# A change to a kernel

A Trainium2 kernel in raw Bass. Each change is traced through the code before it is run; then its result is given, and at the end why.

## The inputs

From the reference program:

~~~python
D_MODEL = 2048
BATCH = 1
SEQ = 256
DEPTH = 2
DIFF_HEADS = 8
DIFF_QK_DIM = 64
DIFF_V_DIM = 128
DIFF_WIDTH = DIFF_HEADS * DIFF_V_DIM
MLA_HEADS = 8
MLA_Q_RANK = 512
MLA_KV_RANK = 512
MLA_NOPE_DIM = 128
MLA_ROPE_DIM = 64
MLA_V_DIM = 128
MLA_WIDTH = MLA_HEADS * MLA_V_DIM
MIX_WIDTH = DIFF_WIDTH + MLA_WIDTH
IN_SIZES = (
    DIFF_HEADS * 2 * DIFF_QK_DIM,
    DIFF_HEADS * 2 * DIFF_QK_DIM,
    DIFF_WIDTH,
    DIFF_WIDTH,
    MLA_Q_RANK,
    MLA_KV_RANK,
    MLA_ROPE_DIM,
    MLA_WIDTH,
)
IN_WIDTH = sum(IN_SIZES)
ROPE_THETA = 10000.0
NUM_BUCKETS = 32
MAX_DISTANCE = 128
BLOCK_Q = 128
EPS = 1e-6
NEG_INF = -1e30
DEPTH_2 = 1
SSM_HEAD_DIM = 64
SSM_HEADS = D_MODEL // SSM_HEAD_DIM
D_SSM = SSM_HEADS * SSM_HEAD_DIM
SSM_GROUPS = 8
HEADS_PER_GROUP = SSM_HEADS // SSM_GROUPS
D_STATE = 128
CONV_WIDTH = 4
SSD_CHUNK = 128
D_XBC = D_SSM + 2 * SSM_GROUPS * D_STATE
ATT_HEAD_DIM = 128
ATT_HEADS = D_MODEL // ATT_HEAD_DIM
D_ATT = ATT_HEADS * ATT_HEAD_DIM
def setup_inputs(seed=0):
    out = dict(first_inputs(seed))
    for name, value in second_inputs(seed + 1).items():
        if name != "x":
            out[name + "_2"] = value
    return out
def setup_inputs(seed=0):
    import zlib
    import numpy as np
    out = dict(_drawn_inputs(seed))
    spreads = {}
    factors = {'diff_subln_g': 5.012, 'mla_q_norm_g': 8.0, 'mla_kv_norm_g': 8.0, 'conv_b_2': 5.491}
    for name, (base, spread) in spreads.items():
        noise = np.random.default_rng([zlib.crc32(name.encode()), seed]).standard_normal(out[name].shape)
        drawn = base * np.exp(spread * noise) if base else spread * noise
        out[name] = __import__('jax').numpy.asarray(drawn.astype(out[name].dtype))
    for name, factor in factors.items():
        out[name] = (out[name] * factor).astype(out[name].dtype)
    return out
~~~

## The kernel

This version passes the check below. Parts that the changes do not touch are left out, as marked.

~~~python
import itertools
import math
from contextlib import ExitStack
import concourse.bass as bass
from concourse import mybir
F32 = mybir.dt.float32
F32R = mybir.dt.float32r
ALU = mybir.AluOpType
ACT = mybir.ActivationFunctionType
P = 128
D = 2048
S = 256
T = S // P
DEPTH = 2
UNIT = 512
KC = 2
CHUNK = KC * UNIT
RING = 4
KT = D // P
# ... lines 20 to 23 left out
MH, NOPE, ROPE, MV = 8, 128, 64, 128
# ... lines 25 to 28 left out
SH, SG, HPG, SN = 32, 8, 4, 128
# ... lines 30 to 35 left out
C_G, C_QG, C_KVG, C_SUB, C_LAM, C_INIT = 0, 16, 20, 24, 152, 408
C_N = 410
B_PRE, B_MLP, B_SSM, B_CW, B_CB, B_DTB, B_AL, B_DS = 0, 16, 32, 48, 176, 208, 240, 272
B_N = 304
ROWS = ((0, P, P), (P, 3 * P, 0))
def unit_order():
# ... lines 42 to 58 left out
    yield from ((("o_ssm", i), UC) for i in range(4))
    yield ("up", 0), UC
    for g in range(1, GROUPS):
        yield ("up", g), UC
        yield from ((("down", g - 1, i), GT // KC) for i in range(4))
    yield from ((("down", GROUPS - 1, i), GT // KC) for i in range(4))
UNITS = {}
N_CHUNKS = 0
# ... lines 67 to 75 stand in the diff
    for key, n in sizes:
        out[key] = at
        at += n
# ... lines 79 to 93 left out
def build(nc, x, layer_c, w_in, w_uq, w_ukv, w_out, rel_table, block_c, rows_c, w_in_2,
          w_out_2, w_up, w_down, c_ident, c_tri, c_mask, c_bucket, c_rope, out):
    with ExitStack() as ctx:
        def sb(name, shape, dt=F32):
            return ctx.enter_context(nc.sbuf_tensor(name, shape, dt))
        def sem(name):
            return ctx.enter_context(nc.semaphore(name))
        pe, act, dve, pool, sp = nc.tensor, nc.scalar, nc.vector, nc.gpsimd, nc.sync
# ... lines 102 to 109 stand in the diff
        ident = sb("ident", [P, P])
        tri = sb("tri", [P, P])
        ones = sb("ones", [P, P])
        masks = sb("masks", [P, 2, S])
        minus_half = sb("minus_half", [P, 1])
        lc = sb("lc", [P, C_N])
        bc = sb("bc", [P, B_N])
        rope = sb("rope", [P, T, 2, ROPE])
        ARENA = 21 * 1024
        arena = sb("arena", [P, ARENA])
        stat = sb("stat", [P, 128])
        def cut(at, *shape):
            n = math.prod(shape)
            assert at + n <= ARENA, (at, n)
            ap = arena[:, at:at + n]
            if len(shape) == 2:
                return ap.rearrange("p (a b) -> p a b", b=shape[1])
            if len(shape) == 3:
                return ap.rearrange("p (a b c) -> p a b c", b=shape[1], c=shape[2])
# ... lines 129 to 136 stand in the diff
            sem(n) for n in ("ld_x", "ld_table", "ld_const", "ld_layer", "ld_bias"))
        ld_gain, vec_out, stored = sem("ld_gain"), sem("vec_out"), sem("stored")
        rounded, split, used = sem("rounded"), sem("split"), sem("used")
        evac_a, evac_v = sem("evac_a"), sem("evac_v")
        turned, turned_hi, turned_lo = sem("turned"), sem("turned_hi"), sem("turned_lo")
        squares, meaned, powered, diagonal = (
            sem("squares"), sem("meaned"), sem("powered"), sem("diagonal"))
        act_step, dve_step = sem("act_step"), sem("dve_step")
        consts_set, bias_made, bias_act, bias_dve = (
            sem("consts_set"), sem("bias_made"), sem("bias_act"), sem("bias_dve"))
        lam_in, lam_exp = sem("lam_in"), sem("lam_exp")
        scored, maxed, exped, weighed, p_turned, p_copied, applied = (
            sem(n) for n in ("scored", "maxed", "exped", "weighed", "p_turned", "p_copied", "applied"))
        o_squared, finished, out_turned, moved_hi, moved_lo = (
            sem(n) for n in ("o_squared", "finished", "out_turned", "moved_hi", "moved_lo"))
        gate_a, gate_ready = sem("gate_a"), sem("gate_ready")
        kr_turned, kr_back, roped, rope_turned, rope_act, rope_dve = (
            sem(n) for n in ("kr_turned", "kr_back", "roped", "rope_turned", "rope_act", "rope_dve"))
        dt_turned, dt_step, dt_exp, dt_ready, dt_summed, dt_sums_out = (
            sem(n) for n in ("dt_turned", "dt_step", "dt_exp", "dt_ready", "dt_summed", "dt_sums_out"))
        xs_turned, xs_copied, z_gate = sem("xs_turned"), sem("xs_copied"), sem("z_gate")
        cb_made, rows_made, decayed, scan_exp, masked, scan_x, scan_y, y_made = (
# ... lines 159 to 165 stand in the diff
        vec = cut(1024, DH, 512)
        bias = cut(19456, DH, S)
        diags = cut(18176, 4, P)
# ... lines 169 to 172 left out
        kr = cut(13 * 1024 + 256, T, ROPE)
        krd = cut(13 * 1024 + 512, T, 2 * ROPE)
        kr_f = cut(13 * 1024 + 768, S)
# ... lines 176 to 187 left out
        qkT2 = cut(4 * 1024, 32, S)
# ... lines 189 to 191 left out
        dt_f = cut(16896, S)
# ... lines 193 to 196 left out
        dA = cut(A + 4 * n2, T, SH)
        acs = cut(A + 5 * n2, 3, SH)
        aneg = cut(A + 7 * n2, SH)
        xbc = cut(4 * 1024, 32, S)
# ... lines 201 to 203 left out
        dec = cut(G + 1024, HPG, 3 * P)
        xdt = cut(G + 2560, T, HPG, HD)
        yb = cut(G + 3072, T, HPG * HD)
# ... lines 207 to 213 stand in the diff
        ss2 = stat[:, 8:10]
        r1, r_keep, r2 = stat[:, 40:42], stat[:, 42:44], stat[:, 44:46]
        def head_stats(e, maps):
# ... lines 217 to 223 left out
        size, landed_at, slot_sum = [CHUNK] * N_CHUNKS, [0] * N_CHUNKS, [0] * RING
        for key, (_, c0, n) in UNITS.items():
# ... lines 226 to 230 left out
        def sp_program():
# ... lines 232 to 234 left out
            def slot_free(c):
                if c >= RING:
                    sp.wait_ge(split, c - RING + 1)
            def load(c, src, n, k):
                slot_free(c)
                dst = raw[:, c % RING, 0:k * n].rearrange("p (k n) -> p k n", k=k)
                sp.dma_start(dst, src.rearrange("(k p) n -> p k n", p=P)).then_inc(landed[c % RING], 32)
            def unit(key, w, col):
                _, c0, n = UNITS[key]
                for j in range(n):
                    load(c0 + j, w[j * KC * P:(j + 1) * KC * P, col:col + UNIT], UNIT, KC)
            def low_rank(key, w, c_at, c_n, h0, hn):
                _, c0, n = UNITS[key]
                for j in range(n):
                    s = (c0 + j) % RING
                    slot_free(c0 + j)
                    for k in range(KC):
                        dst = raw[:, s, k * UNIT:(k + 1) * UNIT].rearrange("p (h c) -> p h c", h=hn)
                        r0 = (j * KC + k) * P
                        sp.dma_start(dst, w[r0:r0 + P, h0:h0 + hn, c_at:c_at + c_n]).then_inc(landed[s], 16)
            for l in range(DEPTH):
# ... lines 256 to 260 left out
                c0 = UNITS["kr", l][1]
# ... lines 262 to 292 left out
            for i in range(4):
                unit(("o_ssm", i), w_out_2[0:D, :], i * UNIT)
            def down(g):
                for i in range(4):
                    unit(("down", g, i), w_down[g * UNIT:(g + 1) * UNIT, :], i * UNIT)
            unit(("up", 0), w_up, 0)
            for g in range(1, GROUPS):
                unit(("up", g), w_up, g * UNIT)
                down(g - 1)
            down(GROUPS - 1)
# ... lines 303 to 315 stand in the diff
                    for kk in range(KC):
                        k = j * KC + kk
# ... lines 318 to 324 stand in the diff
                            pe.matmul(o, wh, al, start=False, stop=False, skip_group_check=True)
# ... lines 326 to 334 stand in the diff
                    for kk in range(KC):
                        k = j * KC + kk
                        wh, wl = w_hi[:, s, kk * UNIT:(kk + 1) * UNIT], w_lo[:, s, kk * UNIT:(kk + 1) * UNIT]
# ... lines 338 to 359 stand in the diff
                    ins.then_inc(used, 1)
            def turn(phase, kp, src, bank, before, scaled=True):
# ... lines 362 to 364 left out
                for kk in range(2):
                    for t in range(T):
                        k = 2 * kp + kk
                        o = pa[:, bank, kk * S + t * P:kk * S + (t + 1) * P]
# ... lines 369 to 409 left out
            for l in range(DEPTH):
# ... lines 411 to 426 left out
                pe.wait_ge(evac_a, OUT_A["kr", l])
                pe.wait_ge(evac_v, OUT_V["kr", l])
# ... lines 429 to 465 left out
                def latent_hook(j):
                    if j == 0:
                        pe.wait_ge(evac_v, OUT_V["kr", l])
# ... lines 469 to 503 left out
                pe.wait_ge(evac_a, OUT_A["vb", l, 1])
                pe.wait_ge(evac_v, OUT_V["vb", l, 1])
# ... lines 506 to 534 left out
                row_unit(("o_mla", l, 0), a_hi, a_lo, 8, o_mla_hook)
                for i in range(1, 4):
                    row_unit(("o_mla", l, i), a_hi, a_lo, 8)
# ... lines 538 to 542 left out
            have_turned("pre", 0)
            def pre_hook(j):
                if j + 3 < UC:
# ... lines 546 to 554 stand in the diff
            pe.wait_ge(evac_v, OUT_V["v2", 3])
            def dil_score(h):
                g = head_no("dil", 0, h)
                pe.wait_ge(maxed, g)
                q, k = qkT2[:, h, :], qkT2[:, AH + h, :]
                pe.matmul(pa[:, 0, 0:P], q[:, 0:P], k[:, 0:P], start=True, stop=True)
                pe.matmul(pa[:, 0, P:3 * P], q[:, P:S], k[:, 0:S], start=True, stop=True).then_inc(scored, 1)
            def dil_slot(slot):
                for h, (score_at, turn_at, apply_at) in enumerate(DIL_AT):
# ... lines 564 to 574 left out
            pe.wait_ge(evac_v, OUT_V["dt",])
# ... lines 576 to 580 left out
            def turn_x(i):
                b = i % 2
                pe.wait_ge(evac_a, OUT_A["conv", i // 2])
# ... lines 584 to 613 left out
            def scan_score(g):
                b_g, c_g = xbc[:, 16 + g, :], xbc[:, 24 + g, :]
                if g == 0:
                    pe.wait_ge(evac_a, OUT_A["conv", 7])
# ... lines 618 to 661 left out
            for i in range(1, 4):
                row_unit(("o_ssm", i), a_hi, a_lo)
# ... lines 664 to 667 left out
            def mlp_hook(j):
# ... lines 669 to 671 left out
                    have_turned("mlp", j + 1)
            def down(g):
                b = g % 2
# ... lines 675 to 683 stand in the diff
            n_step = 0
            def step(ins):
                nonlocal n_step
                n_step += 1
                ins.then_inc(act_step, 1)
                act.wait_ge(act_step, n_step)
            def no_hook(j):
                pass
            def round_chunk(c):
                if c >= N_CHUNKS:
                    return
                s = c % RING
                act.wait_ge(landed[s], landed_at[c])
                if c >= RING:
# ... lines 698 to 721 stand in the diff
                if gain is None:
                    act.copy(a_hi[:, a0 + 2 * kp:a0 + 2 * kp + 2, :],
                             pa[:, bank, :].rearrange("p (k s) -> p k s", k=2)).then_inc(turned_hi, 1)
                    return
                for kk in range(2):
                    k = 2 * kp + kk
                    ins = act.activation(a_hi[:, a0 + k, :], pa[:, bank, kk * S:(kk + 1) * S], ACT.Copy,
                                         scale=gain[:, k:k + 1])
                ins.then_inc(turned_hi, 1)
            def square(dst, src, total):
                return act.activation(dst, src, ACT.Square, accum_out=total)
            def exp_step(g, e, maps, scores):
                _, neg, den, _ = head_stats(e, maps)
# ... lines 735 to 741 left out
            def p_copy(g):
# ... lines 743 to 745 left out
                act.copy(pt_s, pa[:, 2, 0:3 * P]).then_inc(p_copied, 1)
            def move_hi(g, ot, dst):
                act.wait_ge(out_turned, g + 1)
                act.copy(dst, ot).then_inc(moved_hi, 1)
            diff_ot, mla_ot, tail_ot = pa[:, 3, S:2 * S], pa[:, 1, 0:S], pa[:, 2, 0:S]
            for dst, src in ((bucket[0:33, :], c_bucket), (table[0:32, :], rel_table)):
                act.dma_start(dst, src).then_inc(ld_table, 16)
            for dst, src in ((tri[:, :], c_tri), (masks[:, :, :], c_mask), (bc[:, :], block_c),
                             (rope[:, :, :, :], c_rope)):
                act.dma_start(dst, src).then_inc(ld_const, 16)
            for h in range(0, DH, 2):
                act.wait_ge(bias_made, h + 1)
                act.copy(vec[:, h, :], pa[:, h % 4, :]).then_inc(bias_act, 1)
# ... lines 759 to 765 left out
            for l in range(DEPTH):
# ... lines 767 to 782 left out
                act.wait_ge(evac_v, OUT_V["va_za", l, 3])
                act.wait_ge(evac_a, OUT_A["va_za", l, 3])
# ... lines 785 to 810 left out
                act.wait_ge(evac_a, OUT_A["c", l, 1])
# ... lines 812 to 818 left out
                def latent_hook(j):
                    if j == 0:
                        act.wait_ge(kr_turned, l + 1)
                        act.copy(kr, pa[:, 3, 0:T * ROPE].rearrange("p (t c) -> p t c", t=T)).then_inc(kr_back, 1)
# ... lines 823 to 829 left out
                def rope_out():
                    act.wait_ge(rope_turned, l + 1)
                    act.copy(qrT[:, 0:2, :], pa[:, 0, :].rearrange("p (a s) -> p a s", a=2))
                    act.copy(krT, pa[:, 2, 0:S]).then_inc(rope_act, 1)
# ... lines 834 to 838 left out
                act.wait_ge(evac_v, OUT_V["zb", l, 1])
                act.wait_ge(evac_a, OUT_A["zb", l, 1])
# ... lines 841 to 856 left out
                for i in range(4):
                    unit(("o_mla", l, i), none_out, lambda j: mla_slot(16 + j) if i == 0 else None, late=i == 3)
                    c = slice(i * UNIT, (i + 1) * UNIT)
                    act.wait_ge(evac_v, OUT_V["o_mla", l, i])
# ... lines 861 to 868 left out
            pre_col = bc[:, B_PRE:B_PRE + KT]
            for kp in range(3):
                turn_hi("pre", kp, kp % 2, pre_col)
            def pre_hook(j):
# ... lines 873 to 879 stand in the diff
                for h, (score_at, turn_at, apply_at) in enumerate(DIL_AT):
                    g = head_no("dil", 0, h)
# ... lines 882 to 887 left out
            unit(("dt",), none_out, late=True)
            act.wait_ge(dt_step, 3)
            act.activation(aneg, bc[:, B_AL:B_AL + SH], ACT.Exp)
            act.activation(v1, v1, ACT.Exp).then_inc(dt_exp, 1)
            act.wait_ge(evac_a, OUT_A["z2", 3])
            act.wait_ge(evac_v, OUT_V["z2", 3])
# ... lines 894 to 896 left out
            def conv_slot(slot):
                if slot % 2 == 0 and 2 <= slot <= 16:
                    i = (slot - 2) // 2
                    act.wait_ge(xs_turned, i + 1)
                    act.copy(xs[:, :, 2 * P * i:2 * P * (i + 1)],
                             pa[:, i % 2, :].rearrange("p (t c) -> p t c", t=T)).then_inc(xs_copied, 1)
                if slot >= 24:
# ... lines 904 to 910 stand in the diff
                unit(("conv", i), silu_out, lambda j: conv_slot(UC * (i - 4) + j) if i >= 4 else None)
            def scan_slot(slot):
                for g, (score_at, apply_at) in enumerate(SCAN_AT):
                    if slot == apply_at:
                        act.wait_ge(y_gated, g + 1)
                        for t in range(T):
                            ins = square(ysq, yb[:, t, :], stat[:, 28 + t:29 + t])
                            if t == 0:
                                step(ins)
# ... lines 920 to 932 left out
            for i in range(4):
                unit(("o_ssm", i), none_out, ssm_hook if i == 0 else no_hook, late=i == 3)
                c = slice(i * UNIT, (i + 1) * UNIT)
                act.wait_ge(evac_v, OUT_V["o_ssm", i])
# ... lines 937 to 943 left out
            mlp_col = bc[:, B_MLP:B_MLP + KT]
            for kp in range(4):
                turn_hi("mlp", kp, kp, mlp_col)
            def mlp_hook(j):
                if j + 4 < UC:
# ... lines 949 to 968 stand in the diff
                    unit(("down", g, i), none_out)
            up(0)
            for g in range(1, GROUPS):
                up(g)
                down(g - 1)
            down(GROUPS - 1)
            act.wait_ge(evac_v, OUT_V["down", GROUPS - 1, 3])
# ... lines 976 to 981 left out
        def dve_program():
            n_step = n_mean = 0
            def step(ins):
                nonlocal n_step
                n_step += 1
                ins.then_inc(dve_step, 1)
                dve.wait_ge(dve_step, n_step)
            def no_hook(j):
                pass
            def split_chunk(c):
                if c >= N_CHUNKS:
                    return
                s = c % RING
                dve.wait_ge(rounded, c + 1)
# ... lines 996 to 1023 stand in the diff
                if gain is None:
                    hi = a_hi[:, a0 + 2 * kp:a0 + 2 * kp + 2, :]
                    dve.tensor_tensor(a_lo[:, a0 + 2 * kp:a0 + 2 * kp + 2, :],
                                      pa[:, bank, :].rearrange("p (k s) -> p k s", k=2), hi.bitcast(F32),
                                      ALU.subtract).then_inc(turned_lo, 1)
                    return
                for kk in range(2):
                    k = 2 * kp + kk
                    ins = dve.scalar_tensor_tensor(a_lo[:, a0 + k, :], pa[:, bank, kk * S:(kk + 1) * S],
                                                   gain[:, k:k + 1], a_hi[:, a0 + k, :].bitcast(F32),
                                                   ALU.mult, ALU.subtract)
                ins.then_inc(turned_lo, 1)
            def power(ss, width):
                nonlocal n_mean
                n_mean += 1
                dve.tensor_scalar(ss, ss, 1.0 / width, EPS, ALU.mult, ALU.add).then_inc(meaned, 1)
# ... lines 1040 to 1050 left out
            def max_step(g, e, maps, scores, mask, scale, busy):
                mx, neg, _, _ = head_stats(e, maps)
# ... lines 1053 to 1062 left out
            def reciprocal_step(g, e, maps):
                _, _, den, rec = head_stats(e, maps)
                dve.wait_ge(exped, g + 1)
                step(dve.reciprocal(rec, den))
            def move_lo(g, ot, lo, hi):
                dve.wait_ge(moved_hi, g + 1)
                dve.tensor_tensor(lo, ot, hi.bitcast(F32), ALU.subtract).then_inc(moved_lo, 1)
# ... lines 1070 to 1083 left out
            for l in range(DEPTH):
                dve.wait_ge(ld_layer, 16 * (l + 1))
                for i in range(2):
                    at = C_LAM + 128 * i
# ... lines 1088 to 1091 left out
                step(dve.tensor_tensor(stat[:, 62:63], stat[:, 61:62], stat[:, 60:61], ALU.subtract))
                dve.tensor_tensor(stat[:, 62:63], stat[:, 62:63], lc[:, C_INIT:C_INIT + 1], ALU.subtract)
                g_col = lc[:, C_G:C_G + KT]
# ... lines 1095 to 1099 left out
                for i in range(4):
                    unit(("qk", l, i), cols_out(qkT[:, 4 * i + 2:4 * i + 4, :]), qk_hook if i == 0 else no_hook)
                if l == 0:
                    dve.wait_ge(ld_bias, 16)
# ... lines 1104 to 1111 stand in the diff
                    za = tok[:, t, 1024:2048].rearrange("p (h v) -> p h v", h=DH)
                    gain = lc[:, C_SUB:C_SUB + DV].unsqueeze(1).to_broadcast([P, DH, DV])
                    ins = dve.scalar_tensor_tensor(za, za, lc[:, C_INIT + 1:C_INIT + 2], gain, ALU.mult, ALU.mult)
                step(ins)
                def diff_slot(slot):
                    for h, (score_at, turn_at, apply_at, move_at) in enumerate(DIFF_AT):
                        g = head_no("diff", l, h)
                        if slot == score_at:
                            max_step(g, 0, 2, sc[0], bias[:, h, :], DQK ** -0.5, g - 1)
                            reciprocal_step(g, 0, 2)
                            *_, rec = head_stats(0, 2)
# ... lines 1123 to 1150 left out
                dve.wait_ge(evac_v, OUT_V["c", l, 1])
# ... lines 1152 to 1171 left out
                dve.wait_ge(evac_a, OUT_A["uq_rope", l])
                dve.wait_ge(evac_v, OUT_V["uq_rope", l])
# ... lines 1174 to 1225 left out
                for i in range(4):
                    unit(("o_mla", l, i), add_out(xres, i), lambda j: mla_slot(16 + j) if i == 0 else None,
                         late=i == 3)
                    if l == DEPTH - 1:
# ... lines 1230 to 1232 left out
                        dve.wait_ge(evac_v, OUT_V["o_mla", l, i])
# ... lines 1234 to 1243 left out
            for _ in range(2):
                step(dve.tensor_tensor(ss2, ss2, r_keep, ALU.mult))
            power(ss2, D)
            step(dve.tensor_tensor(r1, r_keep, r2, ALU.mult))
            make_diags(2)
            pre_col = bc[:, B_PRE:B_PRE + KT]
            for kp in range(3):
                turn_lo("pre", kp, kp % 2, pre_col)
            def pre_hook(j):
                if j + 3 < UC:
                    turn_lo("pre", j + 3, (j + 3) % 2, pre_col)
                if j == UC - 1:
# ... lines 1256 to 1262 stand in the diff
                for h, (score_at, turn_at, apply_at) in enumerate(DIL_AT):
                    g = head_no("dil", 0, h)
                    if slot == score_at:
                        max_step(g, h % 2, 1, sc2[h % 2], masks[:, 1, :], AD ** -0.5, g - 2 if h else g - 1)
                        reciprocal_step(g, h % 2, 1)
                    if slot == apply_at:
                        dve.wait_ge(applied, g + 1)
                        *_, rec = head_stats(h % 2, 1)
                        o = pa[:, 3, 0:2 * P].rearrange("p (t v) -> p t v", t=2)
                        for t in range(T):
                            ins = dve.tensor_scalar(v2t[:, t, h * AD:(h + 1) * AD], o[:, t, :], rec[:, t:t + 1], None,
                                                    ALU.mult)
# ... lines 1275 to 1282 stand in the diff
                n_dt += 1
                ins.then_inc(dt_step, 1)
                dve.wait_ge(dt_step, n_dt)
            unit(("dt",), dt_out, late=True)
            dve.wait_ge(dt_turned, 1)
            step(dve.tensor_copy(dt, pa[:, 3, 0:T * SH].rearrange("p (t c) -> p t c", t=T)))
            dt_chain(dve.tensor_tensor(dt, dt, bc[:, B_DTB:B_DTB + SH].unsqueeze(1).to_broadcast([P, T, SH]),
                                       ALU.add))
# ... lines 1291 to 1304 left out
            dve.scalar_tensor_tensor(dA, dt, -1.0, aneg.unsqueeze(1).to_broadcast([P, T, SH]), ALU.mult,
                                     ALU.mult).then_inc(dt_ready, 1)
            def dt_sums():
                dve.wait_ge(dt_summed, 1)
                dve.tensor_copy(acs[:, 0, :], pa[:, 3, 0:SH])
                step(dve.tensor_copy(acs[:, 2, :], pa[:, 3, SH:2 * SH]))
                dve.tensor_tensor(acs[:, 1, :], acs[:, 0, :], pa[:, 3, 2 * SH:3 * SH],
                                  ALU.subtract).then_inc(dt_sums_out, 1)
            def conv_slot(slot):
                if slot == 19:
                    dt_sums()
# ... lines 1316 to 1326 stand in the diff
                        step(ins)
                        for f in range(4):
# ... lines 1329 to 1335 stand in the diff
            def scan_slot(slot):
                for g, (score_at, apply_at) in enumerate(SCAN_AT):
                    if slot == apply_at:
                        dve.wait_ge(scan_y, g + 1)
                        dve.tensor_tensor(yb, yb, pa[:, 3, :].rearrange("p (t c) -> p t c", t=T),
                                          ALU.add).then_inc(y_made, 1)
# ... lines 1342 to 1351 left out
                    if slot == score_at:
# ... lines 1353 to 1359 left out
                        for r in range(HPG):
                            h = g * HPG + r
                            for blk, t in ((0, 0), (1, 1), (2, 1)):
                                at = (r % 2) * S + t * P
# ... lines 1364 to 1379 left out
            for i in range(4):
# ... lines 1381 to 1384 left out
                dve.wait_ge(evac_v, OUT_V["o_ssm", i])
# ... lines 1386 to 1392 left out
            for n in range(2 * T):
                t, c = n // 2, slice(n % 2 * (D // 2), (n % 2 + 1) * (D // 2))
                dve.scalar_tensor_tensor(xres[:, t, c], tmp[:, t, c], stat[:, 42 + t:43 + t], xres[:, t, c],
                                         ALU.mult, ALU.add).then_inc(x_half, 1)
# ... lines 1397 to 1400 left out
            mlp_col = bc[:, B_MLP:B_MLP + KT]
            for kp in range(4):
                turn_lo("mlp", kp, kp, mlp_col)
            def mlp_hook(j):
                if j + 4 < UC:
                    turn_lo("mlp", j + 4, (j + 4) % 4, mlp_col)
                if j == UC - 2:
# ... lines 1408 to 1419 stand in the diff
            def down(g):
                for i in range(4):
                    unit(("down", g, i), add_out(mix, i))
            up(0)
            for g in range(1, GROUPS):
                up(g)
                down(g - 1)
            down(GROUPS - 1)
            dve.wait_ge(evac_v, OUT_V["down", GROUPS - 1, 3])
# ... lines 1429 to 1434 left out
            for t in range(T):
                dve.scalar_tensor_tensor(xres[:, t, :], tmp[:, t, :], stat[:, 2 + t:3 + t], xres[:, t, :],
                                         ALU.mult, ALU.add).then_inc(x_out, 1)
        def pool_program():
            n_mean = 0
            def power(dst, src):
# ... lines 1441 to 1444 left out
                pool.tensor_tensor(dst, src, minus_half[:, 0:1].to_broadcast([P, n]), ALU.pow).then_inc(powered, 1)
            def load_layer(l):
                pool.dma_start(lc[:, :], layer_c[l * P:(l + 1) * P, :]).then_inc(ld_layer, 16)
            def load_gain(i, dst):
                pool.dma_start(dst, rows_c[i * P:(i + 1) * P, :]).then_inc(ld_gain, 16)
# ... lines 1450 to 1563 left out
~~~

## The check

Each version is built for the chip and then run in the instruction-level simulator with its race detector on. The run must end, and the outputs must be finite and agree with the reference within bounds. A version can fail by a data race, a semaphore race, a deadlock, NaN or inf, wrong values, a read of memory that it has not written, or a refusal by the build. The simulator fills memory that was never written with NaN and refuses most reads of bytes that still belong to an earlier tile.

## Change 1, to the kernel above

~~~diff
--- before.py
+++ after.py
@@ -67,9 +67,22 @@
 for _key, _n in unit_order():
     UNITS[_key] = (len(UNITS), N_CHUNKS, _n)
     N_CHUNKS += _n
-ACT_KEEPS_OUT = ("kr", "dt", "o_diff", "o_mla", "o_ssm", "down")
+BANKS, BEFORE = {}, {}
+_holder = {}
+for _u, _key in enumerate(UNITS):
+    if _key[0] == "up" or (_key[0] == "qk2" and _key[1] % 2 == 1):
+        BANKS[_key] = (4, 5, 6, 7)
+    elif _key[0] == "qk2":
+        BANKS[_key] = (0, 1, 2, 3)
+    elif _key[0] == "down":
+        BANKS[_key] = (0, 1) if _key[2] % 2 == 0 else (2, 3)
+    else:
+        BANKS[_key] = (0, 1) if _u % 2 == 0 else (2, 3)
+    BEFORE[_key] = max((_holder[b] for b in BANKS[_key] if b in _holder), default=None)
+    _holder.update({b: _u for b in BANKS[_key]})
+ACT_KEEPS_OUT = ("kr", "dt", "o_diff", "o_mla", "o_ssm", "down", "qk2", "up")
 OUT_A = dict(zip(UNITS, itertools.accumulate(key[0] not in ACT_KEEPS_OUT for key in UNITS)))
-OUT_V = dict(zip(UNITS, itertools.accumulate(key[0] != "up" for key in UNITS)))
+OUT_V = dict(zip(UNITS, itertools.accumulate(1 for key in UNITS)))
 KEYS = list(UNITS)
 def offsets(*sizes):
     at, out = 0, {}
@@ -102,8 +115,8 @@
         raw = sb("raw", [P, RING, CHUNK])
         w_hi = sb("w_hi", [P, RING, CHUNK], F32R)
         w_lo = sb("w_lo", [P, RING, CHUNK], F32R)
-        a_hi = sb("a_hi", [P, KT, S], F32R)
-        a_lo = sb("a_lo", [P, KT, S], F32R)
+        a = sb("a", [P, KT, 2, S], F32R)
+        a_hi, a_lo = a[:, :, 0, :], a[:, :, 1, :]
         b_hi = sb("b_hi", [P, 8, S], F32R)
         b_lo = sb("b_lo", [P, 8, S], F32R)
         xres = sb("xres", [P, T, D])
@@ -129,8 +142,10 @@
             return ap
         def flat(ap):
             return ap.rearrange("p a s -> p (a s)")
-        pg = ctx.enter_context(nc.psum_tensor("pg", [P, 2, 2, 512], F32))
-        pa = ctx.enter_context(nc.psum_tensor("pa", [P, 4, 512], F32))
+        ps = ctx.enter_context(nc.psum_tensor("ps", [P, 8, 512], F32))
+        pa = ps[:, 4:8, :]
+        def bank(key, i):
+            return ps[:, BANKS[key][i], :]
         bias_dram = nc.dram_tensor("bias_scratch", (P, DH, 512), F32, kind="Internal").ap()
         landed = [sem(f"landed{s}") for s in range(RING)]
         ld_x, ld_table, ld_const, ld_layer, ld_bias = (
@@ -159,7 +174,7 @@
             sem(n) for n in ("cb_made", "rows_made", "decayed", "scan_exp", "masked", "scan_x",
                              "scan_y", "y_made"))
         y_gated, y_squared, scan_out = sem("y_gated"), sem("y_squared"), sem("scan_out")
-        hidden_r, hidden = sem("hidden_r"), sem("hidden")
+        hidden_sq, hidden_r, hidden = sem("hidden_sq"), sem("hidden_r"), sem("hidden")
         gained, x_half, gain_free, x_out = sem("gained"), sem("x_half"), sem("gain_free"), sem("x_out")
         bucket = cut(0, 512)
         table = cut(512, DH)
@@ -207,7 +222,7 @@
         ysq = cut(G + 3584, HPG * HD)
         mix = cut(4 * 1024, T, D)
         tmp3 = cut(12 * 1024, T, D)
-        h_t = cut(0, 2, 2, UNIT)
+        h_t = arena[:, 0:4 * UNIT].rearrange("p (b i f s) -> p b i f s", b=2, i=2, f=2)
         parts = stat[:, 0:4 * T].rearrange("p (t i) -> p t i", t=T)
         gained_parts = stat[:, 16:16 + 4 * T].rearrange("p (t i) -> p t i", t=T)
         two = stat[:, 12:16].rearrange("p (t i) -> p t i", t=T)
@@ -303,13 +318,13 @@
         def pe_program():
             def no_hook(j):
                 pass
-            def begin(u):
-                if u >= 2:
-                    pe.wait_ge(evac_a, OUT_A[KEYS[u - 2]])
-                    pe.wait_ge(evac_v, OUT_V[KEYS[u - 2]])
+            def begin(key):
+                if BEFORE[key] is not None:
+                    pe.wait_ge(evac_a, OUT_A[KEYS[BEFORE[key]]])
+                    pe.wait_ge(evac_v, OUT_V[KEYS[BEFORE[key]]])
             def col_unit(key, a0=0, hook=no_hook):
-                u, c0, chunks = UNITS[key]
-                begin(u)
+                _, c0, chunks = UNITS[key]
+                begin(key)
                 for j in range(chunks):
                     s = (c0 + j) % RING
                     pe.wait_ge(split, c0 + j + 1)
@@ -318,7 +333,7 @@
                         for f in range(4):
                             wh = w_hi[:, s, kk * UNIT + f * P:kk * UNIT + (f + 1) * P]
                             wl = w_lo[:, s, kk * UNIT + f * P:kk * UNIT + (f + 1) * P]
-                            o = pg[:, u % 2, f // 2, (f % 2) * S:(f % 2 + 1) * S]
+                            o = bank(key, f // 2)[:, (f % 2) * S:(f % 2 + 1) * S]
                             ah, al = a_hi[:, a0 + k, :], a_lo[:, a0 + k, :]
                             first, final = k == 0 and f % 2 == 0, k == chunks * KC - 1
                             pe.matmul(o, wh, ah, start=first, stop=False, skip_group_check=True)
@@ -326,9 +341,26 @@
                             ins = pe.matmul(o, wl, ah, start=False, stop=final, skip_group_check=True)
                     ins.then_inc(used, 1)
                     hook(j)
+            def wide_unit(key, hook=no_hook):
+                _, c0, chunks = UNITS[key]
+                begin(key)
+                for j in range(chunks):
+                    s = (c0 + j) % RING
+                    pe.wait_ge(split, c0 + j + 1)
+                    for kk in range(KC):
+                        k = j * KC + kk
+                        for f in range(4):
+                            wh = w_hi[:, s, kk * UNIT + f * P:kk * UNIT + (f + 1) * P]
+                            wl = w_lo[:, s, kk * UNIT + f * P:kk * UNIT + (f + 1) * P]
+                            pe.matmul(bank(key, f), wh, a[:, k, :, :].rearrange("p i s -> p (i s)"),
+                                      start=k == 0, stop=False, skip_group_check=True)
+                            ins = pe.matmul(bank(key, f)[:, 0:S], wl, a_hi[:, k, :], start=False,
+                                            stop=k == chunks * KC - 1, skip_group_check=True)
+                    ins.then_inc(used, 1)
+                    hook(j)
             def row_unit(key, hi, lo, a0=0, hook=no_hook):
-                u, c0, chunks = UNITS[key]
-                begin(u)
+                _, c0, chunks = UNITS[key]
+                begin(key)
                 for j in range(chunks):
                     s = (c0 + j) % RING
                     pe.wait_ge(split, c0 + j + 1)
@@ -338,22 +370,22 @@
                         for t in range(T):
                             ah = hi[:, a0 + k, t * P:(t + 1) * P]
                             al = lo[:, a0 + k, t * P:(t + 1) * P]
-                            o = pg[:, u % 2, t, :]
+                            o = bank(key, t)
                             pe.matmul(o, ah, wh, start=k == 0, stop=False)
                             pe.matmul(o, ah, wl, start=False, stop=False)
                             ins = pe.matmul(o, al, wh, start=False, stop=k == chunks * KC - 1)
                     ins.then_inc(used, 1)
                     hook(j)
             def narrow_unit(key, n, kc):
-                u, c0, chunks = UNITS[key]
-                begin(u)
+                _, c0, chunks = UNITS[key]
+                begin(key)
                 for j in range(chunks):
                     s = (c0 + j) % RING
                     pe.wait_ge(split, c0 + j + 1)
                     for kk in range(kc):
                         k = j * kc + kk
                         wh, wl = w_hi[:, s, kk * n:(kk + 1) * n], w_lo[:, s, kk * n:(kk + 1) * n]
-                        o = pg[0:n, u % 2, 0, 0:S]
+                        o = bank(key, 0)[0:n, 0:S]
                         pe.matmul(o, wh, a_hi[:, k, :], start=k == 0, stop=False)
                         pe.matmul(o, wh, a_lo[:, k, :], start=False, stop=False)
                         ins = pe.matmul(o, wl, a_hi[:, k, :], start=False, stop=k == chunks * kc - 1)
@@ -546,9 +578,9 @@
                     turn("pre", j + 3, y_tiles, (j + 3) % 2, 2)
                 if j + 1 < UC:
                     have_turned("pre", j + 1)
-            col_unit(("qk2", 0), 0, pre_hook)
+            wide_unit(("qk2", 0), pre_hook)
             for i in range(1, 8):
-                col_unit(("qk2", i))
+                wide_unit(("qk2", i))
             for i in range(4):
                 row_unit(("v2", i), a_hi, a_lo)
             pe.wait_ge(evac_a, OUT_A["v2", 3])
@@ -675,9 +707,9 @@
                 pe.wait_ge(hidden, g + 1)
                 for i in range(4):
                     row_unit(("down", g, i), b_hi[:, 4 * b:4 * b + 4, :], b_lo[:, 4 * b:4 * b + 4, :])
-            col_unit(("up", 0), 0, mlp_hook)
+            wide_unit(("up", 0), mlp_hook)
             for g in range(1, GROUPS):
-                col_unit(("up", g))
+                wide_unit(("up", g))
                 down(g - 1)
             down(GROUPS - 1)
         def act_program():
@@ -698,24 +730,24 @@
                     act.wait_ge(used, c - RING + 1)
                 act.copy(w_hi[:, s, 0:size[c]], raw[:, s, 0:size[c]]).then_inc(rounded, 1)
             def unit(key, evac, hook=no_hook, late=False):
-                u, c0, chunks = UNITS[key]
+                _, c0, chunks = UNITS[key]
                 for j in range(chunks):
                     if not (late and j == chunks - 1):
                         round_chunk(c0 + j + RING)
                     hook(j)
                 act.wait_ge(used, c0 + chunks)
-                evac(u % 2)
+                evac(key)
                 if late:
                     round_chunk(c0 + chunks - 1 + RING)
             def rows_out(dst):
-                def evac(par):
-                    act.copy(dst, pg[:, par, 0, :]).then_inc(evac_a, 1)
+                def evac(key):
+                    act.copy(dst, bank(key, 0)).then_inc(evac_a, 1)
                 return evac
             def cols_out(dst):
-                def evac(par):
-                    act.copy(dst, pg[:, par, 0, :].rearrange("p (f s) -> p f s", f=2)).then_inc(evac_a, 1)
+                def evac(key):
+                    act.copy(dst, bank(key, 0).rearrange("p (f s) -> p f s", f=2)).then_inc(evac_a, 1)
                 return evac
-            def none_out(par):
+            def none_out(key):
                 pass
             def turn_hi(phase, kp, bank, gain=None, a0=0):
                 act.wait_ge(turned, TURN[phase] + kp + 1)
@@ -873,7 +905,7 @@
                 if j + 3 < UC:
                     turn_hi("pre", j + 3, (j + 3) % 2, pre_col)
             for i in range(8):
-                unit(("qk2", i), cols_out(qkT2[:, 4 * i:4 * i + 2, :]), pre_hook if i == 0 else no_hook)
+                unit(("qk2", i), none_out, pre_hook if i == 0 else no_hook)
             for i in range(4):
                 unit(("v2", i), rows_out(v2t[:, 0, i * UNIT:(i + 1) * UNIT]))
             def dil_slot(slot):
@@ -904,7 +936,7 @@
                     act.wait_ge(used, UNITS["conv", 7][1] + slot - 24 + 1)
                     turn_hi("att", slot - 24, 2 + slot % 2)
             for i in range(8):
-                def silu_out(par):
+                def silu_out(key):
                     act.wait_ge(evac_v, OUT_V["conv", i])
                     t4 = xbc[:, 4 * i:4 * i + 4, :]
                     act.activation(t4, t4, ACT.Silu).then_inc(evac_a, 1)
@@ -949,20 +981,10 @@
                     turn_hi("mlp", j + 4, (j + 4) % 4, mlp_col)
             def up(g):
                 b = g % 2
-                def evac(par):
+                def evac(key):
                     for i in range(2):
-                        r = h_t[:, b, i, :]
-                        if g >= 2:
-                            act.wait_ge(hidden, g - 1)
-                        ins = act.activation(r, pg[:, par, i, :], ACT.Relu)
-                        if i == 0:
-                            step(ins)
-                        else:
-                            ins.then_inc(evac_a, 1)
-                            act.wait_ge(evac_a, OUT_A["up", g])
-                        step(act.activation(r, r, ACT.Square))
-                        act.copy(b_hi[:, 4 * b + 2 * i:4 * b + 2 * i + 2, :],
-                                 r.rearrange("p (f s) -> p f s", f=2)).then_inc(hidden_r, 1)
+                        act.wait_ge(hidden_sq, 2 * g + i + 1)
+                        act.copy(b_hi[:, 4 * b + 2 * i:4 * b + 2 * i + 2, :], h_t[:, b, i, :, :]).then_inc(hidden_r, 1)
                 unit(("up", g), evac, mlp_hook if g == 0 else no_hook)
             def down(g):
                 for i in range(4):
@@ -996,28 +1018,32 @@
                 dve.tensor_tensor(w_lo[:, s, 0:size[c]], raw[:, s, 0:size[c]],
                                   w_hi[:, s, 0:size[c]].bitcast(F32), ALU.subtract).then_inc(split, 1)
             def unit(key, evac, hook=no_hook, late=False):
-                u, c0, chunks = UNITS[key]
+                _, c0, chunks = UNITS[key]
                 for j in range(chunks):
                     if not (late and j == chunks - 1):
                         split_chunk(c0 + j + RING)
                     hook(j)
                 dve.wait_ge(used, c0 + chunks)
-                evac(u % 2)
+                evac(key)
                 if late:
                     split_chunk(c0 + chunks - 1 + RING)
             def rows_out(dst):
-                def evac(par):
-                    dve.tensor_copy(dst, pg[:, par, 1, :]).then_inc(evac_v, 1)
+                def evac(key):
+                    dve.tensor_copy(dst, bank(key, 1)).then_inc(evac_v, 1)
                 return evac
             def cols_out(dst):
-                def evac(par):
-                    dve.tensor_copy(dst, pg[:, par, 1, :].rearrange("p (f s) -> p f s", f=2)).then_inc(evac_v, 1)
+                def evac(key):
+                    dve.tensor_copy(dst, bank(key, 1).rearrange("p (f s) -> p f s", f=2)).then_inc(evac_v, 1)
                 return evac
+            def halves_in(dst, key, i):
+                b = BANKS[key][2 * i]
+                both = ps[:, b:b + 2, :].rearrange("p f (i s) -> p f i s", i=2)
+                return dve.tensor_tensor(dst, both[:, :, 0, :], both[:, :, 1, :], ALU.add)
             def add_out(dst, i):
-                def evac(par):
+                def evac(key):
                     d = [dst[:, t, i * UNIT:(i + 1) * UNIT] for t in range(T)]
-                    dve.tensor_tensor(d[0], d[0], pg[:, par, 0, :], ALU.add)
-                    dve.tensor_tensor(d[1], d[1], pg[:, par, 1, :], ALU.add).then_inc(evac_v, 1)
+                    dve.tensor_tensor(d[0], d[0], bank(key, 0), ALU.add)
+                    dve.tensor_tensor(d[1], d[1], bank(key, 1), ALU.add).then_inc(evac_v, 1)
                 return evac
             def turn_lo(phase, kp, bank, gain=None, a0=0):
                 dve.wait_ge(turned_hi, TURN[phase] + kp + 1)
@@ -1104,8 +1130,8 @@
                     dve.wait_ge(ld_const, 64)
                 for i in range(4):
                     unit(("va_za", l, i), rows_out(tok[:, 1, i * UNIT:(i + 1) * UNIT]))
-                def kr_out(par):
-                    dve.tensor_copy(kr_f[0:ROPE, :], pg[0:ROPE, par, 0, 0:S]).then_inc(evac_v, 1)
+                def kr_out(key):
+                    dve.tensor_copy(kr_f[0:ROPE, :], bank(key, 0)[0:ROPE, 0:S]).then_inc(evac_v, 1)
                 unit(("kr", l), kr_out, late=True)
                 dve.wait_ge(gate_a, 2 * l + 1)
                 for t in range(T):
@@ -1256,7 +1282,10 @@
                     for t in range(T):
                         dve.tensor_scalar(xres[:, t, :], tmp[:, t, :], r_keep[:, t:t + 1], None, ALU.mult)
             for i in range(8):
-                unit(("qk2", i), cols_out(qkT2[:, 4 * i + 2:4 * i + 4, :]), pre_hook if i == 0 else no_hook)
+                def wide_out(key):
+                    halves_in(qkT2[:, 4 * i:4 * i + 2, :], key, 0)
+                    halves_in(qkT2[:, 4 * i + 2:4 * i + 4, :], key, 1).then_inc(evac_v, 1)
+                unit(("qk2", i), wide_out, pre_hook if i == 0 else no_hook)
             for i in range(4):
                 unit(("v2", i), rows_out(v2t[:, 1, i * UNIT:(i + 1) * UNIT]))
             def dil_slot(slot):
@@ -1275,8 +1304,8 @@
                         ins.then_inc(finished, 1)
             for i in range(4):
                 unit(("z2", i), rows_out(z[:, 1, i * UNIT:(i + 1) * UNIT]), lambda j: dil_slot(UC * i + j))
-            def dt_out(par):
-                dve.tensor_copy(dt_f[0:SH, :], pg[0:SH, par, 0, 0:S]).then_inc(evac_v, 1)
+            def dt_out(key):
+                dve.tensor_copy(dt_f[0:SH, :], bank(key, 0)[0:SH, 0:S]).then_inc(evac_v, 1)
             n_dt = 0
             def dt_chain(ins):
                 nonlocal n_dt
@@ -1316,11 +1345,11 @@
                 if slot >= 24:
                     turn_lo("att", slot - 24, 2 + slot % 2)
             for i in range(8):
-                def taps_out(par):
-                    ps = [pg[:, par, f // 2, (f % 2) * S:(f % 2 + 1) * S] for f in range(4)]
+                def taps_out(key):
+                    sums = [bank(key, f // 2)[:, (f % 2) * S:(f % 2 + 1) * S] for f in range(4)]
                     for f in range(4):
                         at = 4 * i + f
-                        ins = dve.tensor_scalar(flat(xbc[:, at:at + 1, :]), ps[f],
+                        ins = dve.tensor_scalar(flat(xbc[:, at:at + 1, :]), sums[f],
                                                 bc[:, B_CW + 4 * at + 3:B_CW + 4 * at + 4],
                                                 bc[:, B_CB + at:B_CB + at + 1], ALU.mult, ALU.add)
                     for j in (1, 2, 3):
@@ -1329,7 +1358,7 @@
                             at = 4 * i + f
                             dst = flat(xbc[:, at:at + 1, j:S])
                             tap = B_CW + 4 * at + 3 - j
-                            ins = dve.scalar_tensor_tensor(dst, ps[f][:, 0:S - j], bc[:, tap:tap + 1], dst,
+                            ins = dve.scalar_tensor_tensor(dst, sums[f][:, 0:S - j], bc[:, tap:tap + 1], dst,
                                                            ALU.mult, ALU.add)
                     ins.then_inc(evac_v, 1)
                 unit(("conv", i), taps_out, lambda j: conv_slot(UC * (i - 4) + j) if i >= 4 else None)
@@ -1408,12 +1437,20 @@
                     step(dve.memset(mix, 0.0))
             def up(g):
                 b = g % 2
-                def evac(par):
+                def evac(key):
+                    r = [h_t[:, b, i, :, :] for i in range(2)]
+                    for i in range(2):
+                        if g >= 2:
+                            dve.wait_ge(hidden, g - 1)
+                        ins = halves_in(r[i], key, i)
+                    ins.then_inc(evac_v, 1)
+                    dve.wait_ge(evac_v, OUT_V["up", g])
+                    for i in range(2):
+                        dve.scalar_tensor_tensor(r[i], r[i], 0.0, r[i], ALU.max, ALU.mult).then_inc(hidden_sq, 1)
                     for i in range(2):
                         dve.wait_ge(hidden_r, 2 * g + i + 1)
-                        r3 = h_t[:, b, i, :].rearrange("p (f s) -> p f s", f=2)
                         hi = b_hi[:, 4 * b + 2 * i:4 * b + 2 * i + 2, :]
-                        ins = dve.tensor_tensor(b_lo[:, 4 * b + 2 * i:4 * b + 2 * i + 2, :], r3, hi.bitcast(F32),
+                        ins = dve.tensor_tensor(b_lo[:, 4 * b + 2 * i:4 * b + 2 * i + 2, :], r[i], hi.bitcast(F32),
                                                 ALU.subtract)
                     ins.then_inc(hidden, 1)
                 unit(("up", g), evac, mlp_hook if g == 0 else no_hook)
~~~

### Trace

1. The diff, hunk by hunk.
   - `BANKS`/`BEFORE`/`_holder`: every unit gets explicit PSUM banks. `up` and odd `qk2` get 4 to 7, even `qk2` gets 0 to 3, and the rest get (0,1) or (2,3). `OUT_A` loses `qk2` and `up`, and `OUT_V` now counts every unit.
   - SBUF: `a_hi` and `a_lo` become interleaved views of `a`, [P, 16, 2, 256] F32R.
   - PSUM: `pg` and `pa` become `ps`, eight banks, with `pa = ps[:, 4:8, :]`.
   - Semaphore `hidden_sq` is added, and `h_t` is reshaped.
   - PE: `begin(key)` is new, `wide_unit` is added, and `qk2` and `up` use it.
   - ACT: `qk2` uses `none_out`, and `up` only rounds `h_t` into `b_hi`.
   - DVE: `halves_in` is added, `qk2` uses `wide_out`, and `up` does sum, relu-square and subtract. The other evacuations use `bank(key, i)`.

2. Sizes. `a` holds 16*2*256 = 8192 F32R per partition, equal to the two former tensors. `ps` is 8*512*4 = 16384 B, all of PSUM and again the former sum. `h_t` is 4*512 = 2048 elements, and 2*2*2*256 = 2048. No space growth.

3. Does `wide_unit` form the same product? For each k and f it multiplies `wh` with `a[:, k, :, :]` flattened to 512 columns: columns 0:256 gain wh·ah, and columns 256:512 gain wh·al. The second matmul adds wl·ah to 0:256. Each f has its own bank, and `start=k == 0` covers the whole bank before the second matmul. The sum of the halves is the old three-term product. The width 512 fits one bank and the moving limit. The `stop` on the half-width matmul is harmless in hardware by the Trainium skill's PSUM page, which says `last_mm` has no effect. This closes.

4. Bank succession, `qk2`. `("qk2", 0)` uses banks 0 to 3, and `BEFORE` is the later of the two holders of those pairs, so both are covered by counts that rise in unit order. `("qk2", 1)` uses 4 to 7 and has `BEFORE` None. Could pre-norm transposes still be in `pa`? They use `pa` banks (j+3) % 2, but only in the hook of `("qk2", 0)`. PE calls `have_turned("pre", j + 1)` for j up to 6, so tile 7 is reached before chunk 7 of unit 0. The body of `have_turned` is not printed, but its call protects the reading of `a_hi`/`a_lo`, which ACT and DVE write from those same `pa` banks. This closes with that call. `("qk2", 2)` waits for unit 0's `evac_v`, `("qk2", 3)` for unit 1's.

5. After `qk2`: `("v2", 0)` waits on the last `qk2` holder of its banks, number 6. `dil_score` writes `pa[:, 0]` only after `pe.wait_ge(evac_v, OUT_V["v2", 3])`, later than the evacuation of `("qk2", 7)`. This closes.

6. Operands of `halves_in`: `both[:, :, 0, :]` and `both[:, :, 1, :]` are both in PSUM. The Trainium skill's PSUM page allows a VectorE instruction at most one tensor input from PSUM; with two, the second reads as zeros and no error is reported. On the chip, `qkT2` would then lose the wh·al term. `up` would lose it too. That term is the product with the low part of the activation, a small correction to an F32R product, yet the instruction is illegal in form. Whether the builder rejects it is not shown; the page describes silence rather than a refusal. This is a real fault of uncertain symptom.

7. Bank succession, `up`. `BANKS[("up", 0)] = (4, 5, 6, 7)`, which are exactly `pa` banks 0 to 3. `BEFORE` is `("qk2", 7)`, long finished, so `begin` adds nothing for uses of `pa` made under that name. Who uses `pa` around `("up", 0)`? ACT runs `for kp in range(4): turn_hi("mlp", kp, kp, mlp_col)`, reading `pa[:, kp, :]`. DVE does the same with `turn_lo("mlp", kp, kp, mlp_col)`. Both continue in `mlp_hook` with tile j+4 in `pa` bank (j+4) % 4, for j = 0 to 3. Before the change, `("up", 0)` accumulated in `pg`, disjoint from `pa`.

8. First trip of `("up", 0)`, chunk 0. With UC = 8, four transposed tiles sit in ps banks 4, 5, 6, 7. PE runs k = 0: f = 0 writes bank 4, f = 1 bank 5, f = 2 bank 6, f = 3 bank 7, all with `start=True`. Is there a wait ensuring ACT and DVE have read tiles 1, 2, 3? The waits printed in `wide_unit` are `begin` and `pe.wait_ge(split, c0 + 1)`. Chunk c0's split is issued four chunks ahead, in the unit before, ahead of DVE's `turn_lo("mlp", ...)`. Therefore `split` carries no order with these reads. The printed hook line is `have_turned("mlp", j + 1)`, so tile 1 is awaited only after chunk 0's matmuls. The prologue lines 664 to 667 are omitted.

9. Could an unseen wait for all four tiles in the prologue save it? Follow the hook. After chunk 0, ACT's and DVE's hooks read tile 4 from `pa` bank 0 = ps bank 4, so PE must transpose tile 4 there, while bank 4 holds the partial sum for f = 0 from k = 0, 1. That sum is destroyed. Chunk 1's k = 2 matmul has `start=False` and writes bank 4 again. ACT's read of tile 4 is awaited only through `have_turned("mlp", 4)`, called at j = 3; chunk 1 starts after `have_turned("mlp", 1)`. So chunk 1's write to bank 4 and ACT's `turn_hi("mlp", 4, 0)` read are unordered whatever the prologue does. The same holds for DVE's `turn_lo` and for tiles 5 to 7 in banks 5 to 7. The Trainium skill's PSUM page calls a TensorE write with an ACT or DVE read on one bank and quadrant a collision. Here it is also the same bytes.

10. Middle and last groups. `("up", 1)` waits for `("up", 0)`'s evacuation, `evac_v`. `down` uses (0,1) and (2,3) and waits on the holder two units back. No mlp transposes remain in the `up` units after `("up", 0)`, so the collision is confined to it.

11. The new hidden chain. For g = 0, DVE sums both halves, increments `evac_v`, waits for `OUT_V["up", 0]`, then two squares raise `hidden_sq` to 1 and 2. ACT waits 2g+1 and 2g+2, rounds, and raises `hidden_r`. DVE then waits 1 and 2, subtracts, and raises `hidden`. ALU max with 0 then mult by r gives relu(r)·r, the square. For g = 2, h_t slot 0 waits `hidden >= 1`, already raised on DVE. `b_hi` slot 0 at g = 2 is overwritten while `down(0)` must have read it: ACT's `unit(("down", 0, 3))` is before `up(2)`'s late rounding? The order is up(1), down(0), up(2), and ACT waits `used` for each unit, so `down(0)` matmuls have finished. No cycle is seen in these waits.

12. `taps_out`, `add_out`, `kr_out` and `dt_out` keep their shapes under `bank(key, i)`, with parity `_u % 2` as before. `a_hi` pair writes [P, 2, 256] at step 512 are ordinary access patterns. This closes.

13. Weighing. The unordered bank reuse in `("up", 0)` holds on every schedule: PE writes ps banks 4 to 7 while ACT and DVE still have reads of the mlp transposes there. The clobbered partial sums would also give wrong values, but the race detector meets the unordered pair first. The double PSUM input occurs earlier, in `qk2`; it would pre-empt only if the builder refuses it, which nothing here establishes. The forecast is a data race on PSUM, with a build refusal as the main alternative.

Verdict before the run: it fails with a data race (chance of passing: 3 in 100).

### Result

The version was refused by the build.

~~~text
AssertionError: tensor_tensor: in0 and in1 cannot both be in PSUM; an instruction reads at most one non-scalar input from PSUM (copy one to SBUF first)
  line 1288, in dve_program: unit(("qk2", i), wide_out, pre_hook if i == 0 else no_hook)
  line 1027, in unit: evac(key)
  line 1286, in wide_out: halves_in(qkT2[:, 4 * i:4 * i + 2, :], key, 0)
  line 1041, in halves_in: return dve.tensor_tensor(dst, both[:, :, 0, :], both[:, :, 1, :], ALU.add)
~~~

## Trying a fix

Step 6 found the refused instruction: line 1041 in `halves_in`, reached from `wide_out`, gives `tensor_tensor` two PSUM inputs. `up` shares the helper. Step 9's separate fault also needs a cure: `("up", 0)` sums in banks 4 to 7 while `pa` transposes still use them.

~~~diff
--- before.py
+++ after.py
@@ -71,7 +71,7 @@
 _holder = {}
 for _u, _key in enumerate(UNITS):
-    if _key[0] == "up" or (_key[0] == "qk2" and _key[1] % 2 == 1):
+    if (_key[0] == "up" and _key[1] > 0) or (_key[0] == "qk2" and _key[1] % 2 == 1):
         BANKS[_key] = (4, 5, 6, 7)
-    elif _key[0] == "qk2":
+    elif _key[0] in ("qk2", "up"):
         BANKS[_key] = (0, 1, 2, 3)
     elif _key[0] == "down":
@@ -1039,5 +1039,6 @@
                 b = BANKS[key][2 * i]
                 both = ps[:, b:b + 2, :].rearrange("p f (i s) -> p f i s", i=2)
-                return dve.tensor_tensor(dst, both[:, :, 0, :], both[:, :, 1, :], ALU.add)
+                step(dve.tensor_copy(dst, both[:, :, 1, :]))
+                return dve.tensor_tensor(dst, dst, both[:, :, 0, :], ALU.add)
             def add_out(dst, i):
                 def evac(key):
~~~

The copy leaves one PSUM input, and `step` orders the add behind it. `("up", 0)` moves to banks 0 to 3, where `BEFORE` makes it wait for `o_ssm`; the mlp transposes keep `pa`. Later `up` units follow the calls of `have_turned`. No space is added. The remaining risk is an unprinted reader of the arena ranges that DVE now writes in place of ACT, or a bank user in left-out lines. A pass is likelier than not. Chance of passing: 80 in 100.

The patched version passed the check.

The pass shows that the build accepts the copy followed by the add, and that the whole program meets the check; it was not run on a chip. The patch cures the refusal and keeps the wide matmuls. It gives up the single-instruction sum, and `("up", 0)` now waits for `("o_ssm", 3)`. No run tested the bank hunk alone. The detector found no race in the later `up` units either; that `have_turned` is what orders them is likely only, as its body is left out.

## Why change 1 failed

One VectorE instruction may take at most one tensor input from PSUM, by the Trainium skill's PSUM page and by the build's own assertion. Before the change the rule was never touched: `cols_out` read one PSUM operand, and `add_out` added a PSUM bank to an SBUF tensor. Unit sums lay in `pg`, apart from the transposes in `pa`.

On a chip. The build refuses this version, so no program exists and nothing reaches a chip.

The trace in hindsight. Step 6 found the two PSUM inputs and the rule, then left the case open: "Whether the builder rejects it is not shown". Step 13 ranked the bank reuse above it. The check lists a refusal by the build among the failures, and every version is built before the race detector runs. An operand's memory can be seen without running anything, so the refusal deserved the first rank.

Three side remarks are wrong. Step 4 says that the pre-norm transposes use `pa` only in the hook of `("qk2", 0)`, but `for kp in range(3)` with `turn_hi("pre", kp, kp % 2, pre_col)` reads the first three tiles from `pa` before that unit. Step 10 says that `down` waits on the holder two units back. In the groups of `down` units between the first and the last, i = 0 and 1 have an `up` unit in between and wait on the holder three units back; for the first group the holder of i = 0 and 1 is an `o_ssm` unit, further back than two. Step 12 says that the banks keep parity `_u % 2` as before, but `down`, whose sums `add_out` reads, takes its banks from `_key[2] % 2`.

Steps 7 to 9 name a second fault, `("up", 0)` in banks 4 to 7 beside the mlp transposes. The printed `turn_hi("mlp", kp, kp, mlp_col)` and `pa = ps[:, 4:8, :]` support the overlap, and the patched version moves that unit to banks 0 to 3. No run met the fault by itself, and step 9's "whatever the prologue does" claims more than the printed lines show, because the bodies of the turning helpers are partly left out.

To carry over. When a change replaces PSUM evacuation copies with an add of two PSUM views, count the PSUM tensor inputs of each VectorE instruction; more than one is a build refusal here, and it comes before any race in the same version.
